# A change to a kernel

A Trainium2 kernel in raw Bass. Each change is traced through the code before it is run; then its result is given, and at the end why.

## The inputs

From the reference program:

~~~python
D_MODEL = 2048
BATCH = 1
SEQ = 256
DEPTH = 1
HEAD_DIM = 64
N_MIX_HEADS = D_MODEL // HEAD_DIM
A_HEADS = 3 * N_MIX_HEADS // 8
B_GROUPS = N_MIX_HEADS // 4
C_HEADS = N_MIX_HEADS - A_HEADS - B_GROUPS
A_WIDTH = A_HEADS * HEAD_DIM
B_WIDTH = B_GROUPS * HEAD_DIM
C_WIDTH = C_HEADS * HEAD_DIM
D_MIX = A_WIDTH + B_WIDTH + C_WIDTH
DILATED_PATTERNS = ((128, 1), (512, 4), (2048, 16))
BLOCK = 128
REL_BUCKETS = 32
REL_MAX_DISTANCE = 2048
CHUNK = 128
W_LORA = 64
A_LORA = 64
G_LORA = 256
C_LORA = W_LORA + A_LORA + G_LORA
C_IN_COLS = 3 * C_WIDTH + C_LORA
RWKV_GN_EPS = 64e-5
MEM_TOKENS = 256
MEM_HEADS = 4
MEM_HEAD_DIM = 128
MEM_INNER = MEM_HEADS * MEM_HEAD_DIM
D_FF = 5632
CONV_WIDTH = 3
IN_COLS = 3 * A_WIDTH + 2 * B_WIDTH + C_IN_COLS
NORM_EPS = 1e-6
NEG_INF = -1e30
DEPTH_2 = 2
HEAD_DIM_2 = 128
WINDOW = 128
RMS_EPS = 1e-6
NEG_INF_2 = -1e30
SWA_HEADS = 8
SWA_KV_HEADS = 2
SWA_WIDTH = SWA_HEADS * HEAD_DIM_2
SWA_KV_WIDTH = SWA_KV_HEADS * HEAD_DIM_2
def setup_inputs(seed=0):
    out = dict(first_inputs(seed))
    for name, value in second_inputs(seed + 1).items():
        if name != "x":
            out[name + "_2"] = value
    return out
def setup_inputs(seed=0):
    import zlib
    import numpy as np
    out = dict(_drawn_inputs(seed))
    spreads = {}
    factors = {'rwkv_a0': 3.366,
     'rwkv_k_k': 8.0,
     'rwkv_ln_bias': 8.0,
     'ffn_conv_b': 7.701,
     'norm_g_2': 8.0,
     'swa_sink_2': 8.0,
     'mla_q_norm_2': 8.0,
     'mla_w_uq_2': 3.237,
     'mla_kv_norm_2': 8.0,
     'diff_lambda_2': 2.766,
     'diff_subln_2': 8.0,
     'final_norm_2': 2.865}
    for name, (base, spread) in spreads.items():
        noise = np.random.default_rng([zlib.crc32(name.encode()), seed]).standard_normal(out[name].shape)
        drawn = base * np.exp(spread * noise) if base else spread * noise
        out[name] = jnp.asarray(drawn.astype(out[name].dtype))
    for name, factor in factors.items():
        out[name] = (out[name] * factor).astype(out[name].dtype)
    return out
~~~

## The kernel

This version passes the check below. Parts that the changes do not touch are left out, as marked.

~~~python
from contextlib import ExitStack
import math
import numpy as np
import concourse.bass as bass
from concourse import mybir
F32 = mybir.dt.float32
F32R = mybir.dt.float32r
I32 = mybir.dt.int32
ALU = mybir.AluOpType
ACT = mybir.ActivationFunctionType
AX = mybir.AxisListType
P = 128
S = 256
TB = S // P
D = 2048
KB = D // P
HD = 64
A_H, B_G, C_H = 12, 8, 12
A_W, B_W, C_W = A_H * HD, B_G * HD, C_H * HD
CB = C_W // P
M_H, M_D = 4, 128
M_I = M_H * M_D
D_FF = 5632
FB = D_FF // P
REL = 32
EPS, GN_EPS = 1e-6, 64e-5
NEG = -1e30
BIG = 1e30
LAYERS = 2
Z_COLS = 3 * A_W + 2 * B_W + 3 * C_W + 384
W2_COLS = 5824
L2_HALF = 32
PARAM_BLOCKS = [("g_mix", 16), ("g_mem", 16), ("g_ffn", 16), ("g_src", 16), ("g_l0", 16), ("g_l1", 16),
# ... lines 34 to 39 left out
N_PARAM = _n
class Program:
    ENGINES = ("pe", "act", "dve", "pool", "sp")
    def __init__(self, nc, ctx):
        self.queue = {e: [] for e in self.ENGINES}
        self.done = {e: ctx.enter_context(nc.semaphore(f"done_{e}")) for e in self.ENGINES}
        self.count = dict.fromkeys(self.ENGINES, 0)
        self.dma_sems = {}
        self.nc, self.ctx = nc, ctx
    def wait(self, engine, *after):
        for token in flat(after):
            self.queue[engine].append(lambda e, i, t=token: e.wait_ge(t[0], t[1]))
    def do(self, engine, fn, *after):
        self.wait(engine, *after)
        self.count[engine] += 1
        self.queue[engine].append(lambda e, i: fn(e).then_inc(self.done[engine], 1))
        return (self.done[engine], self.count[engine])
    def quiet(self, engine, fn, *after):
        self.wait(engine, *after)
        self.queue[engine].append(lambda e, i: fn(e))
    def dma(self, engine, out, in_, name, *after):
        if name not in self.dma_sems:
            self.dma_sems[name] = [self.ctx.enter_context(self.nc.semaphore(name)), 0]
        entry = self.dma_sems[name]
        entry[1] += 16
        self.wait(engine, *after)
        self.queue[engine].append(lambda e, i: e.dma_start(out, in_).then_inc(entry[0], 16))
        return (entry[0], entry[1])
    def all_done(self):
        return [(self.done[e], self.count[e]) for e in self.ENGINES if self.count[e]]
    def loop(self, n, bodies):
        for engine, body in bodies.items():
            def run(e, _i, body=body):
                with e.Fori(0, n) as i:
                    body(e, i)
            self.queue[engine].append(run)
    def once(self, i, bodies):
        for engine, body in bodies.items():
            self.queue[engine].append(lambda e, _i, body=body: body(e, i))
def flat(x):
    for t in x:
        if t is None:
            continue
        if isinstance(t, tuple) and len(t) == 2 and isinstance(t[1], int):
            yield t
        else:
            yield from flat(t)
def hybrid_two_blocks(nc, I, out):
    with ExitStack() as ctx:
        def sb(name, shape, dt=F32):
            return ctx.enter_context(nc.sbuf_tensor(name, shape, dt))
        prog = Program(nc, ctx)
        do, quiet, dma, wait = prog.do, prog.quiet, prog.dma, prog.wait
        base = -(-nc.sbuf_base // 32) * 32
        h_hi = sb("h_hi", [P, KB, S], F32R)
# ... lines 95 to 101 left out
        ARENA = 22400
        arena = sb("arena", [P, ARENA])
# ... lines 104 to 107 left out
        PS = ctx.enter_context(nc.psum_tensor("PS", [P, 8, 512], F32))
        def view(t, at, dims):
            n = int(np.prod(dims))
            v = t[:, at:at + n]
            if len(dims) == 1:
                return v
            names = "abcd"[:len(dims)]
            return v.rearrange(f"p ({' '.join(names)}) -> p {' '.join(names)}",
                               **{c: d for c, d in zip(names[1:], dims[1:])})
        def sp_(at, *dims):
            return view(spare, at, dims)
        def ar(at, *dims):
            return view(arena, at, dims)
        def sd(at, *dims):
            return view(side, at, dims)
        def par(name, k=0):
            return params[:, PARAM_AT[name] + k:PARAM_AT[name] + k + 1]
        def bcast(name, at, n):
            return bass.AP(I[name].tensor, at, [[0, P], [1, n]])
        small_at = [0]
        def col(n):
            a = small_at[0]
            small_at[0] += n
            assert small_at[0] <= 512
            return small[:, a:a + n]
        sem = {n: ctx.enter_context(nc.semaphore(n)) for n in
# ... lines 134 to 136 left out
        right_landed = [ctx.enter_context(nc.semaphore(f"right_landed{j}")) for j in range(4)]
        LO_CREDIT, UNIT_CREDIT, EVAC_CREDIT = 4, 2, 2
        state = {"unit": 0, "group": 0, "left": None}
        def load_unit(e, U, slot, dst_dims, src):
            e.wait_ge(sem["lo_made"], U + 1)
            dst = raw[:, slot, :dst_dims[0] * dst_dims[1]].rearrange("p (k n) -> p k n", k=dst_dims[0])
            if isinstance(src, tuple):
                half = dst_dims[1] // 2
                e.dma_start(dst[:, :, half:], src[1]).then_inc(right_landed[slot], 16)
                dst, src = dst[:, :, :half], src[0]
            e.dma_start(dst, src).then_inc(landed[slot], 16)
        def split_hi(e, U, quad, slot, n):
            e.wait_ge(landed[slot], quad * 16 + 16)
            e.wait_ge(sem["unit_used"], U + 1)
            e.activation(w_hi[:, slot % 2, :n], raw[:, slot, :n], ACT.Copy).then_inc(sem["hi_made"], 1)
        def split_lo(e, U, slot, n):
            e.wait_ge(sem["hi_made"], U + 1)
            e.tensor_tensor(w_lo[:, slot % 2, :n], raw[:, slot, :n],
                            w_hi[:, slot % 2, :n].bitcast(F32), ALU.subtract).then_inc(sem["lo_made"], 1)
        def three_pass(e, ps, l_hi, l_lo, r_hi, r_lo, start, stop, skip=False):
            e.matmul(ps, l_hi, r_hi, start=start, stop=False, skip_group_check=skip)
            e.matmul(ps, l_hi, r_lo, start=False, stop=False, skip_group_check=skip)
            return e.matmul(ps, l_lo, r_hi, start=False, stop=stop, skip_group_check=skip)
        def products(name, src, n_groups, evac_act, evac_dve, tok_cols=None, ch_cols=None, n_cols=512,
# ... lines 161 to 170 left out
            def group(g, parity, U, quad, first_slot):
                bank = [2 * parity, 2 * parity + 1]
                def sp(e):
                    for j in range(units):
                        load_unit(e, U + j, (first_slot + j) % 4, (kb_per_unit, n_cols), src(g, j))
                def act(e, j):
                    if halves:
                        e.wait_ge(right_landed[j], g * 16 + 16)
                    split_hi(e, U + j, quad, (first_slot + j) % 4, n)
                def dve(e, j):
                    split_lo(e, U + j, (first_slot + j) % 4, n)
                def pe(e, js=range(units)):
# ... lines 183 to 185 left out
                    for j in js:
# ... lines 187 to 204 left out
                        if ch_cols:
                            c0, w = ch_cols
                            for c in range(w // P):
                                for k in range(kb_per_unit):
# ... lines 209 to 211 left out
                                    last = three_pass(e, o, wh[:, k, ws], wl[:, k, ws], h_hi[:, kk, :],
                                                      h_lo[:, kk, :], kk == 0 and c % 2 == 0,
                                                      kk == units * kb_per_unit - 1, True)
                        last.then_inc(sem["unit_used"], 1)
                def evac(e, which):
                    e.wait_ge(sem["unit_used"], UNIT_CREDIT + U + units)
                    fn, b = (evac_act, 0) if which == "act" else (evac_dve, 1)
                    fn(e, g, parity if finish else PS[:, bank[b], :]).then_inc(sem[which + "_evac"], 1)
                def end(e, which):
                    if finish:
                        finish[which](e, g, parity)
                return {"sp": sp, "act": act, "dve": dve, "pe": pe, "evac": evac, "end": end}
            def at(g):
                U = U0 + units * g
                return group(g, (G0 + g) % 2, U, U // 4, U % 4)
            def splitter(which):
                def one(e, g, grp, prev):
                    for j in range(units):
                        grp[which](e, j)
                        if j == min(1, units - 1) and prev is not None:
                            prev["evac"](e, which)
                    if prev is not None:
                        prev["end"](e, which)
                return one
# ... lines 236 to 256 left out
            else:
# ... lines 258 to 263 left out
                def body(engine):
                    def run(e, i):
                        for k in range(2):
                            g = i * 2 + (1 + k)
                            U = i * (2 * units) + (U0 + units * (1 + k))
# ... lines 269 to 294 left out
        def w_cols(w, col0, stride=512, n_cols=512):
            v = w.rearrange("(k p) n -> p k n", p=P)
            return lambda g, j: v[:, 4 * j:4 * j + 4, bass.ds(g * stride + col0, n_cols)]
        def evac_pair(dst_a, dst_b):
            def act(e, g, bank):
                d = dst_a(g)
                return e.activation(d, bank[:, :_n(d)], ACT.Copy)
            def dve(e, g, bank):
                d = dst_b(g)
                return e.tensor_copy(d, bank[:, :_n(d)])
            return act, dve
        def _n(ap):
            return int(np.prod(ap.shape[1:]))
        def to_tokens(dst, col0):
            return evac_pair(lambda g: dst[:, 0, bass.ds(g * 512 + col0, 512)],
                             lambda g: dst[:, 1, bass.ds(g * 512 + col0, 512)])
        def to_channels(at, blk0):
            return evac_pair(lambda g: arena[:, bass.ds(g * 1024 + (at + blk0 * S), 512)],
                             lambda g: arena[:, bass.ds(g * 1024 + (at + blk0 * S + 512), 512)])
# ... lines 314 to 316 left out
        def next_bank():
            b = 4 + bank_turn[0] % 4
            bank_turn[0] += 1
            return b
        def fence_banks():
            f = prog.all_done()
            for b in work_bank_free:
                work_bank_free[b] = list(f)
            return f
        lanes = [dict(bank=2 * n, tbank=2 * n + 1, s=sp_(1024 * n, 512), p=sp_(1024 * n + 512, 512),
                      stat=(col(2), col(2), col(2)), free=[]) for n in range(4)]
        def side_by_side(*jobs):
            while jobs:
                jobs = [job for job in jobs if next(job, "end") != "end"]
                yield
        def run_lanes(jobs, on=lanes):
            jobs = list(jobs)
            running = [(lane, None) for lane in on]
            while running:
                nxt = []
                for lane, job in running:
                    if job is None:
                        if not jobs:
                            continue
                        job = jobs.pop(0)(lane)
                    nxt.append((lane, None if next(job, "end") == "end" else job))
                running = nxt
        def rstd_of(ssq, out_col, width, eps, n, after):
            t = do("dve", lambda e: e.tensor_scalar(out_col, ssq, 1.0 / width, eps, ALU.mult, ALU.add), after)
            t = do("dve", lambda e: e.reciprocal(out_col, out_col), t)
            return do("act", lambda e: e.activation(out_col, out_col, ACT.Sqrt), t)
        def sum_squares(src, junk, after, psum=False):
            ssq = col(2)
            if psum:
                return ssq, [do("act", lambda e, t=t: e.activation(junk(t), src(t), ACT.Square,
                                                                   accum_out=ssq[:, t:t + 1]), after)
                             for t in range(TB)]
            a = do("act", lambda e: e.activation(junk(0), src(0), ACT.Square, accum_out=ssq[:, 0:1]), after)
            b = do("dve", lambda e: e.scalar_tensor_tensor(out=junk(1), in0=src(1), scalar=1.0, in1=src(1),
                                                           op0=ALU.mult, op1=ALU.mult,
                                                           accum_out=ssq[:, 1:2]), after)
            return ssq, [a, b]
        def to_h(src, gain, after, n_blocks=KB, dst=None):
# ... lines 360 to 392 left out
        def norm_to_h(src, scaled, gain, after):
            ssq, t = sum_squares(lambda t: src[:, t, :], lambda t: scaled[:, t, :], after)
            rstd = col(2)
            t = rstd_of(ssq, rstd, D, EPS, 2, t)
            out_t = []
            for tb in range(TB):
                out_t.append(do("dve", lambda e, tb=tb: e.tensor_scalar(
                    scaled[:, tb, :], src[:, tb, :], rstd[:, tb:tb + 1], None, ALU.mult), t))
            return to_h(scaled, gain, [out_t, after])
        def add_normed(y, g_bcast, junk, after, psum=False):
            ssq, t = sum_squares(y, junk, after, psum)
            rstd = col(2)
            t = rstd_of(ssq, rstd, D, EPS, 2, t)
            last = []
            for tb in range(TB):
                a = do("dve", lambda e, tb=tb: e.scalar_tensor_tensor(
                    out=junk(tb), in0=y(tb), scalar=rstd[:, tb:tb + 1], in1=g_bcast, op0=ALU.mult,
                    op1=ALU.mult), t)
                last.append(do("dve", lambda e, tb=tb: e.tensor_tensor(
                    x[:, tb, :], x[:, tb, :], junk(tb), ALU.add), a))
            return last
        Z_QK, Z_V, Z_B, Z_C = 0, 3072, 4608, 6656
        CAT = 12032
        K_MEM, V_MEM = 16128, 17152
        HANKEL = 18176
        GAINS = 20352
# ... lines 419 to 425 left out
        for engine, name, n in (("sp", "lo_made", LO_CREDIT), ("pe", "unit_used", UNIT_CREDIT),
                                ("act", "act_evac", EVAC_CREDIT), ("dve", "dve_evac", EVAC_CREDIT)):
            prog.queue[engine].append(lambda e, i, s=sem[name], n=n: e.sem_inc(s, n))
        TBL, ONEHOT, WROW = 21248, 21264, 21648
# ... lines 430 to 452 left out
        def vb(t):
            def f(e, g, bank):
                if t == 0:
                    e.activation(z_v[:, t, 512:768], bank[:, 0:256], ACT.Copy)
                    return e.activation(z_b[:, t, 0:256], bank[:, 256:512], ACT.Copy)
                e.tensor_copy(z_v[:, t, 512:768], bank[:, 0:256])
                return e.tensor_copy(z_b[:, t, 0:256], bank[:, 256:512])
            return f
# ... lines 461 to 473 left out
        vt = cat[:, :, A_W + B_W:]
        def shift(k0, k1, turn):
            diff, z = ar(CAT + (A_W + B_W) * turn, k1 - k0, S), zc[:, k0:k1, :]
            t1 = do("dve", lambda e: e.tensor_tensor(diff[:, :, 1:], z[:, :, :S - 1], z[:, :, 1:], ALU.subtract),
                    t_c_out, t_shift)
            t2 = do("dve", lambda e: e.tensor_scalar(diff[:, :, 0:1], z[:, :, 0:1], -1.0, None, ALU.mult))
            yield
            for k in range(k0, k1):
                t = do("dve", lambda e, k=k: e.scalar_tensor_tensor(
                    out=zc[:, k, :], in0=diff[:, k - k0, :], scalar=par("mu", k), in1=zc[:, k, :],
                    op0=ALU.mult, op1=ALU.add), t1, t2)
            t_shift[:] = [t]
            yield
# ... lines 487 to 501 left out
        def prepare_c():
            for turn, k0 in enumerate((18, 15, 12, 0, 3, 6, 9)):
                yield from shift(k0, k0 + 3, turn % 2)
            t_act.append(do("act", lambda e: e.activation(zc[0:HD, 18, :], zc[0:HD, 18, :], ACT.Tanh), t_shift))
            t_act.append(do("act", lambda e: e.activation(zc[:, 19:21, :], zc[:, 19:21, :], ACT.Sigmoid), t_shift))
            yield
            for n in range(CB // 2):
                yield from v_to_tokens(n, next_bank())
        SW, SBIAS = 21248, 22272
# ... lines 511 to 513 left out
        t_sg = dma("act", ln_gain, bcast("sgu_norm_gain", 0, B_W), "sgu_in", t_h)
        def norm_part(c0, w, junk, after):
            ssq, t = sum_squares(lambda t_: cat[:, t_, c0:c0 + w], junk, after)
            rstd = col(2)
            t = rstd_of(ssq, rstd, w, EPS, 2, t)
            return [do("dve", lambda e, t_=t_: e.tensor_scalar(
                cat[:, t_, c0:c0 + w], cat[:, t_, c0:c0 + w], rstd[:, t_:t_ + 1], None, ALU.mult), t)
                for t_ in range(TB)]
# ... lines 522 to 566 left out
        def mix_groups(n, b, wt, after):
# ... lines 568 to 585 left out
            yield
        t_shift, t_act, t_v, t_b_out = [], [], [], []
        fill = prepare_c()
        t_b_out += products("b1", w_cols(w_in, 3 * A_W + 256), 1, *to_tokens(z_b, 256), tok_cols=(0, 512), more=True,
                            rolled=False, fill=fill)
        fill = side_by_side(fill, spatial_gating())
        products("qk", w_cols(w_in, 0), 3, *to_channels(Z_QK, 0), ch_cols=(0, 512), more=True, rolled=False,
                 fill=fill)
        t_z = products("v0", w_cols(w_in, 2 * A_W), 1, *to_tokens(z_v, 0), tok_cols=(0, 512), rolled=False,
                       fill=fill)
        for _ in fill:
            pass
        t_tanh, t_sig = t_act
        zqk = ar(Z_QK, 12, S)
        def dilated_head(h, lane):
            rows = slice(HD * (h % 2), HD * (h % 2) + HD)
            bank, tbank, free = lane["bank"], lane["tbank"], lane["free"]
            p_, pt_ = lane["p"][:, 0:384], lane["s"][:, 0:384]
            nm, den, _ = lane["stat"]
            blk, kblk = zqk[:, h // 2, :], zqk[:, 6 + h // 2, :]
            wait("pe", t_z, t_hankel, free)
            for t_, (o, w) in enumerate(((0, P), (P, S))):
                quiet("pe", lambda e, t_=t_, o=o, w=w: e.matmul(
                    PS[:, bank, o:o + w], blk[rows, t_ * P:(t_ + 1) * P], kblk[rows, 0:w], start=True, stop=False))
                t_s = do("pe", lambda e, o=o, w=w: e.matmul(
                    PS[:, bank, o:o + w], exch[:, :], hankel[:, h, S - w:S], start=False, stop=True))
            yield
            t1 = do("dve", lambda e: e.tensor_reduce(nm[:, 0:1], PS[:, bank, 0:P], AX.X, ALU.max), t_s, free)
            t2 = do("dve", lambda e: e.tensor_reduce(nm[:, 1:2], PS[:, bank, P:384], AX.X, ALU.max))
            t3 = do("dve", lambda e: e.tensor_scalar(nm, nm, -0.125, None, ALU.mult), t1, t2)
            t_e = [do("act", lambda e, t_=t_, o=o, w=w: e.activation(
                p_[:, o:o + w], PS[:, bank, o:o + w], ACT.Exp, bias=nm[:, t_:t_ + 1], scale=0.125,
                accum_out=den[:, t_:t_ + 1]), t3, free) for t_, (o, w) in enumerate(((0, P), (P, S)))]
            yield
            wait("pe", t_e)
            for o in range(3):
                fn = lambda e, o=o: e.transpose(PS[:, tbank, o * P:(o + 1) * P], p_[:, o * P:(o + 1) * P], ident[:, :])
                t_t = do("pe", fn) if o == 2 else quiet("pe", fn)
            yield
            t_r = do("dve", lambda e: e.reciprocal(den, den), t_e)
            t_c = do("act", lambda e: e.activation(pt_, PS[:, tbank, 0:384], ACT.Copy), t_t)
            yield
            wait("pe", t_c)
            vp = slice((h // 2) * P, (h // 2) * P + P)
            quiet("pe", lambda e: e.matmul(PS[:, bank, 0:P], pt_[:, 0:P], z_v[:, 0, vp], start=True, stop=True))
            quiet("pe", lambda e: e.matmul(PS[:, bank, P:2 * P], pt_[:, P:2 * P], z_v[:, 0, vp], start=True, stop=False))
            t_o = do("pe", lambda e: e.matmul(PS[:, bank, P:2 * P], pt_[:, 2 * P:3 * P], z_v[:, 1, vp], start=False,
                                              stop=True))
            yield
            done = [do("dve", lambda e, t_=t_: e.tensor_scalar(
                cat[:, t_, h * HD:(h + 1) * HD], PS[:, bank, t_ * P + (h % 2) * HD:t_ * P + (h % 2) * HD + HD],
                den[:, t_:t_ + 1], None, ALU.mult), t_o, t_r) for t_ in range(TB)]
            lane["free"] = [t_o, t_c, done]
        f = fence_banks()
        for lane in lanes:
            lane["free"] = [t_z, f]
        run_lanes([lambda lane, h=h: dilated_head(h, lane) for h in range(A_H)])
        fence_banks()
        t_a = norm_part(0, A_W, lambda t_: sd(t_ * 4096, A_W), prog.all_done())
        fence = prog.all_done()
        wait("sp", fence)
        LORA, GUP = 18176, 18944
        MASKS, YT = 0, 3332
        LE = 21056
        dma("sp", arena[0:HD, LORA:LORA + C_W], I["rwkv_w_up"][0], "lora_in")
        dma("sp", arena[HD:P, LORA:LORA + C_W], I["rwkv_a_up"][0], "lora_in")
        dma("sp", ar(GUP, 2, C_W), I["rwkv_g_up"][0].rearrange("(k p) n -> p k n", p=P), "lora_in")
        dma("sp", ar(MASKS, 1282), I["masks"], "lora_in")
        t_lora = dma("sp", arena[:, 1284:1796].bitcast(I32), I["pair_mask"], "lora_in")
        level_mask = lambda l: ar(MASKS + P * l, P)
        level0_t = ar(MASKS + 7 * P, P)
        head_sum = ar(MASKS + 8 * P, P)
        head_two = ar(MASKS + 9 * P, 2)
        pair_mask = arena[:, 1284:1796].bitcast(I32)
        all_ones = ar(MASKS + 9 * P + 2, P)
        yt = ar(YT, TB, C_W)
        one_minus_ka, bonus = col(CB), col(2 * C_H)
        t_ka = do("dve", lambda e: e.tensor_scalar(one_minus_ka, params[:, PARAM_AT["k_a"]:PARAM_AT["k_a"] + CB],
                                                   -1.0, 1.0, ALU.mult, ALU.add), fence)
        bonus3 = bonus.rearrange("p (t h) -> p t h", t=TB)
        RATE = math.exp(-0.5)
        sets = [dict(mats=sd(0, 4, 4, P), kk=sd(2048, S), a=sd(2304, S), bt=sd(2560, S), r=sd(2816, 2, P),
                     sa=sd(3072, 2, P), s1=sd(3328, HD), X=sd(3392, 4, P), XT=sd(3904, 4, P), U=sd(4416, 4, P),
                     banks=(4, 5), L=ar(LE, S), E=ar(LE + S, S)),
                dict(mats=sd(4928, 4, 4, P), kk=sd(6976, S), a=sd(7232, S), bt=sd(7488, S),
                     r=ar(20480, 2, P), sa=ar(20736, 2, P), s1=sd(7744, HD), X=ar(4868, 4, P), XT=ar(5380, 4, P),
                     U=ar(5892, 4, P), banks=(6, 7), L=ar(LE + 2 * S, S), E=ar(LE + 3 * S, S)),
                dict(mats=sp_(0, 4, 4, P), kk=sp_(2048, S), a=sp_(2304, S), bt=sp_(2560, S), r=sp_(2816, 2, P),
                     sa=sp_(3072, 2, P), s1=sp_(3328, HD), X=sp_(3392, 4, P), XT=sp_(3904, 4, P), U=sp_(4416, 4, P),
                     banks=(0, 1), L=sp_(4928, S), E=sp_(5184, S))]
        fence = prog.all_done()
        for st in sets:
            st["zeroed"] = do("pool", lambda e, m=st["mats"]: e.memset(m, 0.0), fence)
            st["free"] = []
        bc4 = lambda m: m.unsqueeze(1).to_broadcast([P, 4, P])
        cols2 = {}
        def rwkv_block(b, st):
            A, B = st["banks"]
            mats, X, XT, U, kk, a, L, E = (st[n] for n in ("mats", "X", "XT", "U", "kk", "a", "L", "E"))
            bt, R, SA, S1 = st["bt"], st["r"], st["sa"], st["s1"]
            r, k = zc[:, b, :], zc[:, CB + b, :]
            u0, u1 = U[:, 0:2, :].rearrange("p i t -> p (i t)"), U[:, 2:4, :].rearrange("p i t -> p (i t)")
            bs = slice(b * P, (b + 1) * P)
            free = st["free"]
            t = do("pe", lambda e: e.matmul(PS[:, A, 0:S], arena[0:HD, LORA + b * P:LORA + (b + 1) * P],
                                           zc[0:HD, 18, :], start=True, stop=True), t_lora, t_tanh, free)
            t = do("pe", lambda e: e.matmul(PS[:, A, S:2 * S], arena[HD:P, LORA + b * P:LORA + (b + 1) * P],
                                            zc[HD:P, 18, :], start=True, stop=True), t)
# ... lines 694 to 774 left out
            for l in range(1, 7):
                for i in range(4):
                    fn = lambda e, i=i: e.matmul(psA[:, i, :], mats[:, i, 0, :], X[:, i, :], start=True, stop=True)
                    if i == 0:
                        wait("pe", t_x_, t_xt)
                    t = do("pe", fn) if i == 3 else quiet("pe", fn)
                yield
                t_u = do("dve", lambda e, l=l: e.tensor_tensor(U, psA, bc4(level_mask(l)), ALU.mult), t, t_al)
                wait("pe", t_u, t_b_read)
                for i in range(4):
                    fn = lambda e, i=i: e.matmul(psA[:, i, :], U[:, i, :], XT[:, i, :], start=True, stop=True)
                    t = do("pe", fn) if i == 3 else quiet("pe", fn)
                if l < 6:
                    for i in range(4):
                        fn = lambda e, i=i: e.matmul(psB[:, i, :], XT[:, i, :], U[:, i, :], start=True, stop=True)
                        t2 = do("pe", fn) if i == 3 else quiet("pe", fn)
                yield
                if l < 6:
                    t_x_ = do("dve", lambda e: e.tensor_tensor(X, X, psB, ALU.add), t2)
                    t_b_read = [t_x_]
                t_xt = do("dve", lambda e: e.tensor_tensor(XT, XT, psA, ALU.add), t, t2 if l < 6 else None)
            def solve(c, t_state):
                for h in range(2):
                    i, hs = 2 * c + h, slice(b * P + h * HD, b * P + (h + 1) * HD)
                    last = c == 0
                    fn = lambda e, i=i, hs=hs, h=h, last=last: e.matmul(
                        PS[:, B, h * HD:(h + 1) * HD], mats[:, i, 2, :], vt[:, c, hs], start=True, stop=last)
                    if h == 0:
                        wait("pe", t_v, t_b_read, t_state)
                    t = do("pe", fn, t if h else None)
                    if c == 1:
                        rows = slice(HD * h, HD * h + HD)
                        t = do("pe", lambda e, h=h, rows=rows: e.matmul(
                            PS[:, B, h * HD:(h + 1) * HD], kk[rows, P:2 * P], S1[rows, :], start=False, stop=True), t)
                t = do("act", lambda e: e.activation(R[:, c, :], PS[:, B, 0:P], ACT.Copy, scale=-1.0), t, free)
                for h in range(2):
                    fn = lambda e, h=h: e.matmul(PS[:, A, h * HD:(h + 1) * HD], XT[:, 2 * c + h, :],
                                                 R[:, c, h * HD:(h + 1) * HD], start=True, stop=True)
                    t = do("pe", fn, t, t_xt)
                return do("dve", lambda e: e.tensor_copy(SA[:, c, :], PS[:, A, 0:P]), t, free)
            t_sa0 = solve(0, [])
            yield
            quiet("pe", lambda e: e.matmul(PS[:, B, 0:P], bt[:, 0:P], SA[:, 0, :], start=True, stop=False),
                  t_sa0, t_bt)
            t = do("pe", lambda e: e.matmul(PS[:, B, 0:P], bt[:, P:2 * P], vt[:, 0, bs], start=False, stop=True))
            t_st = [do("act", lambda e, h=h: e.activation(
                S1[HD * h:HD * h + HD, :], PS[HD * h:HD * h + HD, B, HD * h:HD * h + HD], ACT.Copy,
                scale=end[HD * h:HD * h + HD, :]), t, t_end) for h in range(2)]
            yield
            t_sa1 = solve(1, t_st)
            yield
            wait("pe", t_sa1)
            for i in range(4):
                c, h = i // 2, i % 2
                rows, hs, o = slice(HD * h, HD * h + HD), slice(h * HD, (h + 1) * HD), PS[:, B, i * HD:(i + 1) * HD]
                vs = slice(b * P + h * HD, b * P + (h + 1) * HD)
                t = do("pe", lambda e, i=i, c=c, hs=hs, o=o: e.matmul(o, mats[:, i, 1, :], SA[:, c, hs], start=True,
                                                                  stop=False), t if i == 3 else None)
                t = do("pe", lambda e, i=i, c=c, vs=vs, o=o: e.matmul(o, mats[:, i, 3, :], vt[:, c, vs],
                                                                      start=False, stop=c == 0))
                if c:
                    t = do("pe", lambda e, rows=rows, o=o: e.matmul(o, r[rows, P:2 * P], S1[rows, :],
                                                                    start=False, stop=True), t)
            t = do("act", lambda e: e.activation(yt[:, :, bs], PS[:, B, 0:2 * P].rearrange(
                "p (c n) -> p c n", c=TB), ACT.Copy), t)
            st["free"] = [t, t_sa1, t_end]
            yield
        run_lanes([lambda st, b=b: rwkv_block(b, st) for b in range(CB)], on=sets)
        fence = fence_banks()
        LNG, LNB = 1536, 2304
        dma("sp", sd(LNG, C_W), bcast("rwkv_ln_gain", 0, C_W), "ln_in", fence)
        t_ln = dma("sp", sd(LNB, C_W), bcast("rwkv_ln_bias", 0, C_W), "ln_in")
        NH = TB * C_H
        y3, tmp3 = ar(YT, NH, HD), sd(0, NH, HD)
        over = lambda c: c.unsqueeze(2).to_broadcast([P, NH, HD])
        y_mean, y_var = col(NH), col(NH)
        t = do("dve", lambda e: e.tensor_reduce(y_mean, y3, AX.X, ALU.add), fence)
        t = do("dve", lambda e: e.tensor_scalar(y_mean, y_mean, 1.0 / HD, None, ALU.mult), t)
        t_y = do("dve", lambda e: e.tensor_tensor(y3, y3, over(y_mean), ALU.subtract), t)
# ... lines 854 to 856 left out
        t = do("dve", lambda e: e.tensor_tensor(y3, y3, over(y_var), ALU.mult), t)
        yv, tmpv = ar(YT, TB, C_W), sd(0, TB, C_W)
        rep = lambda a: sd(a, C_W).unsqueeze(1).to_broadcast([P, TB, C_W])
        t = do("dve", lambda e: e.tensor_tensor(yv, yv, rep(LNG), ALU.mult), t, t_ln)
        t = do("dve", lambda e: e.tensor_tensor(yv, yv, rep(LNB), ALU.add), t)
        by_head = lambda a: a.rearrange("p t (h n) -> p t h n", h=C_H)
        t2 = do("dve", lambda e: e.tensor_tensor(
            by_head(tmpv), by_head(vt), bonus3.unsqueeze(3).to_broadcast([P, TB, C_H, HD]), ALU.mult))
        t = do("dve", lambda e: e.tensor_tensor(yv, yv, tmpv, ALU.add), t, t2)
        gup = ar(GUP, 2, C_W)
        HC = C_W // 2
        wait("pe", fence)
        for t_ in range(TB):
            for n in range(2):
                for k in range(2):
                    fn = lambda e, t_=t_, n=n, k=k: e.matmul(
                        PS[:, 4 + 2 * t_ + n, 0:HC], zc[:, 19 + k, t_ * P:(t_ + 1) * P],
                        gup[:, k, n * HC:(n + 1) * HC], start=k == 0, stop=k == 1)
                    t_g = do("pe", fn) if k else quiet("pe", fn)
        for t_ in range(TB):
            for n in range(2):
                t_c = do("dve", lambda e, t_=t_, n=n: e.tensor_tensor(
                    cat[:, t_, A_W + B_W + n * HC:A_W + B_W + (n + 1) * HC], yv[:, t_, n * HC:(n + 1) * HC],
                    PS[:, 4 + 2 * t_ + n, 0:HC], ALU.mult), t, t_g)
        fence = fence_banks()
        t_gain = dma("sp", gains, bcast("sandwich_gains", 1 * D, D), "gains_in", fence)
        def mix_gain(k):
            return par("attn_gain", k) if k < 6 else par("sgu_gain", k - 6) if k < 10 else 1.0
# ... lines 885 to 888 left out
        t_xn = add_normed(lambda t: y[:, t, :], gains, lambda t: cat[:, t, :], [t_y, t_gain])
        def attend(n, pairs, scale, v, put, bias=None, sink=None, after=()):
            def head(h, lane):
                s_, p_ = lane["s"], lane["p"]
                bank, tbank, free = lane["bank"], lane["tbank"], lane["free"]
                nm, den, ex = lane["stat"]
                wait("pe", after, free)
                ops = pairs(h)
                for t_ in range(TB):
# ... lines 898 to 947 left out
        def put_in(dst):
            return lambda h, t_, ps, rden, after: do("dve", lambda e: e.tensor_scalar(
                dst[:, t_, h * P:(h + 1) * P], ps, rden, None, ALU.mult), after)
# ... lines 951 to 955 left out
        fence = attend(M_H, lambda h: [(q_mem[:, h, :], k_mem[:, h, :])], M_D ** -0.5,
                       lambda h: v_mem[:, :, h * P:(h + 1) * P], put_in(o_mem), after=[t_q, fence_banks()])
# ... lines 958 to 964 left out
        CONV = 16128
        conv = ar(CONV, 2, 4, S)
        ff = {n: ctx.enter_context(nc.semaphore(n)) for n in ("taps", "gelu_made", "gated")}
        GATED_CREDIT = 2
        prog.queue["dve"].append(lambda e, i: e.sem_inc(ff["gated"], GATED_CREDIT))
        G0 = state["group"]
        def channel(name, g, half, c, j=0):
            at_ = PARAM_AT[name] + (j * 2 + half) * FB + c
            return params[:, bass.ds(g * 2 + at_, 1)]
        def up_act(e, g, parity):
            e.wait_ge(ff["gated"], g + 1)
            for m in range(4):
                half, c = m // 2, m % 2
                last = e.activation(conv[:, parity, m, :], PS[:, 2 * parity + half, c * S:(c + 1) * S], ACT.Identity,
                                    scale=channel("conv_w", g, half, c, 2), bias=channel("conv_b", g, half, c))
            return last
        def up_dve(e, g, parity):
            e.wait_ge(sem["act_evac"], EVAC_CREDIT + G0 + g + 1)
            for back in (1, 2):
# ... lines 984 to 991 left out
                if back == 1:
                    last.then_inc(ff["taps"], 1)
            return last
        def gate_act(e, g, parity):
            e.wait_ge(sem["dve_evac"], EVAC_CREDIT + G0 + g + 1)
            e.activation(conv[:, parity, 0:2, :], conv[:, parity, 0:2, :], ACT.Gelu_apprx_tanh)\
             .then_inc(ff["gelu_made"], 1)
        def gate_dve(e, g, parity):
            e.wait_ge(ff["gelu_made"], g + 1)
            flat2 = lambda a: a.rearrange("p c n -> p (c n)")
            e.tensor_tensor(act_ff[:, bass.ds(g * (2 * S), 2 * S)], flat2(conv[:, parity, 0:2, :]),
                            flat2(conv[:, parity, 2:4, :]), ALU.mult).then_inc(ff["gated"], 1)
# ... lines 1004 to 1012 left out
        state["unit"] += FB
        def down(q, quad, U, first, final):
            def sp(e):
                for j in range(4):
                    load_unit(e, U + j, j, (1, 2048), w_down[:, bass.ds(q * 4 + j, 1), :])
            def rows(j):
                return act_ff[:, bass.ds(q * (4 * S) + j * S, S)]
            def act(e):
                for j in range(4):
                    e.wait_ge(sem["unit_used"], U + j + 1)
                    e.activation(h_hi[:, j % 2, :], rows(j), ACT.Copy).then_inc(ff_hi, 1)
                    split_hi(e, U + j, quad, j, 2048)
            def dve(e):
                for j in range(4):
                    e.wait_ge(ff_hi, q * 4 + j + 1)
                    e.tensor_tensor(h_lo[:, j % 2, :], rows(j), h_hi[:, j % 2, :].bitcast(F32), ALU.subtract)\
                     .then_inc(ff_lo, 1)
                    split_lo(e, U + j, j, 2048)
            def pe(e):
                for j in range(4):
                    s = j % 2
                    e.wait_ge(ff_lo, q * 4 + j + 1)
                    e.wait_ge(sem["lo_made"], LO_CREDIT + U + j + 1)
                    for t in range(TB):
                        for n in range(4):
                            ws = slice(n * 512, (n + 1) * 512)
                            last = three_pass(e, PS[:, 4 * t + n, :], h_hi[:, s, t * P:(t + 1) * P],
                                              h_lo[:, s, t * P:(t + 1) * P], w_hi[:, s, ws], w_lo[:, s, ws],
                                              first and j == 0, final and j == 3)
                    last.then_inc(sem["unit_used"], 1)
            return {"sp": sp, "act": act, "dve": dve, "pe": pe}
        ff_hi, ff_lo = (ctx.enter_context(nc.semaphore(n)) for n in ("ff_hi", "ff_lo"))
        fence = fence_banks()
        wait("act", t_u, t_gated)
        wait("dve", t_u, t_gated)
        wait("pe", t_u, fence)
        NQ = FB // 4
        for q, rolled in ((0, False), (1, True), (NQ - 1, False)):
# ... lines 1051 to 1060 left out
        fence = fence_banks()
        ZT, ZTOK = 0, 4608
        NT_COLS = 3520
        zt2, ztok = ar(ZT, 18, S), ar(ZTOK, TB, NT_COLS)
        W_UQ, W_UKV, DIST, DISTM = 16128, 18432, 20480, 20992
        SINK, LAM, SUBLN, TRIG, INV, POS = 21504, 21512, 21768, 21896, 22024, 22056
# ... lines 1067 to 1070 left out
        for t_ in range(TB):
            dma("sp", pos_i[:, S + t_:S + t_ + 1], bass.AP(I["positions_2"].tensor, t_ * P, [[1, P], [1, 1]]),
                "pos_in")
# ... lines 1074 to 1103 left out
        AV, AG, CQ, CKV, KR, BG, CV, CG = 0, 256, 1280, 1664, 1920, 1984, 2496, 3008
        MQ, MK, MV, QRT, KRT, CQT, CKVT = 3072, 4096, 5120, 6144, 6656, 6912, 7680
        slopes = lambda n: [2.0 ** (-8.0 * (i + 1) / n) for i in range(n)]
        t_prev = [t_xn]
        def second_layer(layer, t_prev):
# ... lines 1109 to 1131 left out
            SC = P ** -0.5
# ... lines 1133 to 1160 left out
            QR, ROT, TMP = 0, 640, 1408
# ... lines 1162 to 1239 left out
            def put_diff(j, t_, ps, rden, after):
                h, second = j // 2, j % 2
                d = cat[:, t_, 1536 + h * P:1536 + (h + 1) * P]
                if not second:
                    return do("dve", lambda e: e.tensor_scalar(d, ps, rden, None, ALU.mult), after)
                t = do("dve", lambda e: e.tensor_tensor(rden, rden, neg_lam, ALU.mult), after, t_lam)
                return do("dve", lambda e: e.scalar_tensor_tensor(out=d, in0=ps, scalar=rden, in1=d, op0=ALU.mult,
                                                                  op1=ALU.add), t)
            DSC = 64 ** -0.5
# ... lines 1249 to 1252 left out
            NV = TB * 4
# ... lines 1254 to 1274 left out
            def add_rows(e, g, bank):
                xs = x[:, 1, bass.ds(g * 512, 512)]
                return e.tensor_tensor(xs, xs, bank, ALU.add)
# ... lines 1278 to 1283 left out
        FG = 4096
# ... lines 1285 to 1289 left out
        for t_ in range(TB):
# ... lines 1291 to 1297 left out
        for name, deco in (("sp", block.sync), ("pe", block.tensor), ("act", block.scalar),
                           ("dve", block.vector), ("pool", block.gpsimd)):
            def run(e, name=name):
                for f in prog.queue[name]:
                    f(e, 0)
            deco(run)
_DIRECT = ["x", "mem", "rel_bias_table", "sandwich_gains", "w_in", "w_out", "sgu_norm_gain", "sgu_w",
# ... lines 1305 to 1322 left out
    masks = np.zeros((P, 1282), np.float32)
# ... lines 1324 to 1338 left out
def kernel(**inputs):
# ... lines 1340 to 1352 left out
    for name, v in laid.items():
        v = np.ascontiguousarray(v)
        arrays[f"in_{name}"] = v
        aps[name] = nc.dram_tensor(f"in_{name}", v.shape, mybir.dt.from_np(v.dtype), kind="ExternalInput").ap()
    aps["scratch"] = nc.dram_tensor("bias_rows", (A_H, 384), F32, kind="Internal").ap()
    out = nc.dram_tensor("out_0", (1, S, D), F32, kind="ExternalOutput").ap()
# ... lines 1359 to 1362 left out
~~~

## The check

Each version is built for the chip and then run in the instruction-level simulator with its race detector on. The run must end, and the outputs must be finite and agree with the reference within bounds. A version can fail by a data race, a semaphore race, a deadlock, NaN or inf, wrong values, a read of memory that it has not written, or a refusal by the build. The simulator fills memory that was never written with NaN and refuses most reads of bytes that still belong to an earlier tile.

## Change 1, to the kernel above

~~~diff
--- before.py
+++ after.py
@@ -597,6 +597,36 @@
             pass
         t_tanh, t_sig = t_act
         zqk = ar(Z_QK, 12, S)
+        LORA, GUP = 4608, 18176
+        MASKS, PAIR = 6144, 7426
+        YT, LE = 3072, 20736
+        fence = prog.all_done()
+        wait("sp", t_z, fence)
+        dma("sp", arena[0:HD, LORA:LORA + C_W], I["rwkv_w_up"][0], "lora_in")
+        dma("sp", arena[HD:P, LORA:LORA + C_W], I["rwkv_a_up"][0], "lora_in")
+        dma("sp", sp_(MASKS, 1282), I["masks"], "lora_in")
+        t_lora = dma("sp", sp_(PAIR, 512).bitcast(I32), I["pair_mask"], "lora_in")
+        level_mask = lambda l: sp_(MASKS + P * l, P)
+        level0_t = sp_(MASKS + 7 * P, P)
+        head_sum = sp_(MASKS + 8 * P, P)
+        head_two = sp_(MASKS + 9 * P, 2)
+        all_ones = sp_(MASKS + 9 * P + 2, P)
+        pair_mask = sp_(PAIR, 512).bitcast(I32)
+        def rwkv_lane(banks, mem, mats, r=None, sa=None, s1=None, solve=None, le=None):
+            at_, first = mem
+            return dict(banks=banks, mats=mats, kk=at_(first, S), a=at_(first + S, S), bt=at_(first + 2 * S, S),
+                        r=r[0](r[1], 2, P), sa=sa[0](sa[1], 2, P), s1=s1[0](s1[1], P),
+                        X=solve[0](solve[1], 4, P), XT=solve[0](solve[1] + 512, 4, P),
+                        U=solve[0](solve[1] + 1024, 4, P), L=le[0](le[1], S), E=le[0](le[1] + S, S), free=[])
+        sets = [rwkv_lane((4, 5), (sd, 2048), sd(0, 4, 4, P), r=(sd, 2816), sa=(sd, 3072), s1=(sd, 3328),
+                          solve=(sd, 3456), le=(ar, LE)),
+                rwkv_lane((6, 7), (sd, 7040), sd(4992, 4, 4, P), r=(ar, 20224), sa=(ar, 20480), s1=(sd, 7808),
+                          solve=(ar, 0), le=(ar, LE + 512)),
+                rwkv_lane((0, 1), (sp_, 0), sp_(4096, 4, 4, P), r=(sp_, 768), sa=(sp_, 1024), s1=(ar, 5376),
+                          solve=(sp_, 1280), le=(sp_, 2816))]
+        for st in sets:
+            do("pool", lambda e, m=st["s1"]: e.memset(m, 0.0), t_z, fence)
+            st["zeroed"] = do("pool", lambda e, m=st["mats"]: e.memset(m, 0.0))
         def dilated_head(h, lane):
             rows = slice(HD * (h % 2), HD * (h % 2) + HD)
             bank, tbank, free = lane["bank"], lane["tbank"], lane["free"]
@@ -640,43 +670,15 @@
         for lane in lanes:
             lane["free"] = [t_z, f]
         run_lanes([lambda lane, h=h: dilated_head(h, lane) for h in range(A_H)])
-        fence_banks()
-        t_a = norm_part(0, A_W, lambda t_: sd(t_ * 4096, A_W), prog.all_done())
-        fence = prog.all_done()
-        wait("sp", fence)
-        LORA, GUP = 18176, 18944
-        MASKS, YT = 0, 3332
-        LE = 21056
-        dma("sp", arena[0:HD, LORA:LORA + C_W], I["rwkv_w_up"][0], "lora_in")
-        dma("sp", arena[HD:P, LORA:LORA + C_W], I["rwkv_a_up"][0], "lora_in")
-        dma("sp", ar(GUP, 2, C_W), I["rwkv_g_up"][0].rearrange("(k p) n -> p k n", p=P), "lora_in")
-        dma("sp", ar(MASKS, 1282), I["masks"], "lora_in")
-        t_lora = dma("sp", arena[:, 1284:1796].bitcast(I32), I["pair_mask"], "lora_in")
-        level_mask = lambda l: ar(MASKS + P * l, P)
-        level0_t = ar(MASKS + 7 * P, P)
-        head_sum = ar(MASKS + 8 * P, P)
-        head_two = ar(MASKS + 9 * P, 2)
-        pair_mask = arena[:, 1284:1796].bitcast(I32)
-        all_ones = ar(MASKS + 9 * P + 2, P)
+        fence = fence_banks()
+        dma("sp", ar(GUP, 2, C_W), I["rwkv_g_up"][0].rearrange("(k p) n -> p k n", p=P), "g_up_in", fence)
+        norm_part(0, A_W, lambda t_: ar(1536 + t_ * A_W, A_W), fence)
         yt = ar(YT, TB, C_W)
         one_minus_ka, bonus = col(CB), col(2 * C_H)
         t_ka = do("dve", lambda e: e.tensor_scalar(one_minus_ka, params[:, PARAM_AT["k_a"]:PARAM_AT["k_a"] + CB],
                                                    -1.0, 1.0, ALU.mult, ALU.add), fence)
         bonus3 = bonus.rearrange("p (t h) -> p t h", t=TB)
         RATE = math.exp(-0.5)
-        sets = [dict(mats=sd(0, 4, 4, P), kk=sd(2048, S), a=sd(2304, S), bt=sd(2560, S), r=sd(2816, 2, P),
-                     sa=sd(3072, 2, P), s1=sd(3328, HD), X=sd(3392, 4, P), XT=sd(3904, 4, P), U=sd(4416, 4, P),
-                     banks=(4, 5), L=ar(LE, S), E=ar(LE + S, S)),
-                dict(mats=sd(4928, 4, 4, P), kk=sd(6976, S), a=sd(7232, S), bt=sd(7488, S),
-                     r=ar(20480, 2, P), sa=ar(20736, 2, P), s1=sd(7744, HD), X=ar(4868, 4, P), XT=ar(5380, 4, P),
-                     U=ar(5892, 4, P), banks=(6, 7), L=ar(LE + 2 * S, S), E=ar(LE + 3 * S, S)),
-                dict(mats=sp_(0, 4, 4, P), kk=sp_(2048, S), a=sp_(2304, S), bt=sp_(2560, S), r=sp_(2816, 2, P),
-                     sa=sp_(3072, 2, P), s1=sp_(3328, HD), X=sp_(3392, 4, P), XT=sp_(3904, 4, P), U=sp_(4416, 4, P),
-                     banks=(0, 1), L=sp_(4928, S), E=sp_(5184, S))]
-        fence = prog.all_done()
-        for st in sets:
-            st["zeroed"] = do("pool", lambda e, m=st["mats"]: e.memset(m, 0.0), fence)
-            st["free"] = []
         bc4 = lambda m: m.unsqueeze(1).to_broadcast([P, 4, P])
         cols2 = {}
         def rwkv_block(b, st):
@@ -793,52 +795,50 @@
                     t_x_ = do("dve", lambda e: e.tensor_tensor(X, X, psB, ALU.add), t2)
                     t_b_read = [t_x_]
                 t_xt = do("dve", lambda e: e.tensor_tensor(XT, XT, psA, ALU.add), t, t2 if l < 6 else None)
-            def solve(c, t_state):
+            def own(bank, c=0):
+                return PS[:, bank, :].rearrange("p (q n) -> p q n", n=HD)[:, 4 * c:4 * c + 4:3, :]
+            two = lambda ap: ap.rearrange("p (h n) -> p h n", h=2)
+            def solve(c, t_state, t_free):
+                wait("pe", t_v, t_free, t_state, st["zeroed"])
                 for h in range(2):
-                    i, hs = 2 * c + h, slice(b * P + h * HD, b * P + (h + 1) * HD)
-                    last = c == 0
-                    fn = lambda e, i=i, hs=hs, h=h, last=last: e.matmul(
-                        PS[:, B, h * HD:(h + 1) * HD], mats[:, i, 2, :], vt[:, c, hs], start=True, stop=last)
-                    if h == 0:
-                        wait("pe", t_v, t_b_read, t_state)
-                    t = do("pe", fn, t if h else None)
-                    if c == 1:
-                        rows = slice(HD * h, HD * h + HD)
-                        t = do("pe", lambda e, h=h, rows=rows: e.matmul(
-                            PS[:, B, h * HD:(h + 1) * HD], kk[rows, P:2 * P], S1[rows, :], start=False, stop=True), t)
-                t = do("act", lambda e: e.activation(R[:, c, :], PS[:, B, 0:P], ACT.Copy, scale=-1.0), t, free)
+                    o = PS[:, B, h * P:(h + 1) * P]
+                    fn = lambda e, o=o, h=h: e.matmul(o, mats[:, 2 * c + h, 2, :], vt[:, c, bs], start=True, stop=c == 0)
+                    t = do("pe", fn) if h and not c else quiet("pe", fn)
+                    if c:
+                        fn = lambda e, o=o: e.matmul(o, kk[:, P:2 * P], S1, start=False, stop=True)
+                        t = do("pe", fn) if h else quiet("pe", fn)
+                t = do("act", lambda e: e.activation(two(R[:, c, :]), own(B), ACT.Copy, scale=-1.0), t, free)
+                wait("pe", t, t_xt)
                 for h in range(2):
-                    fn = lambda e, h=h: e.matmul(PS[:, A, h * HD:(h + 1) * HD], XT[:, 2 * c + h, :],
-                                                 R[:, c, h * HD:(h + 1) * HD], start=True, stop=True)
-                    t = do("pe", fn, t, t_xt)
-                return do("dve", lambda e: e.tensor_copy(SA[:, c, :], PS[:, A, 0:P]), t, free)
-            t_sa0 = solve(0, [])
+                    fn = lambda e, h=h: e.matmul(PS[:, A, h * P:(h + 1) * P], XT[:, 2 * c + h, :], R[:, c, :],
+                                                 start=True, stop=True)
+                    t = do("pe", fn) if h else quiet("pe", fn)
+                return do("dve", lambda e: e.tensor_copy(two(SA[:, c, :]), own(A)), t, free)
+            t_sa0 = solve(0, [], t_b_read)
             yield
             quiet("pe", lambda e: e.matmul(PS[:, B, 0:P], bt[:, 0:P], SA[:, 0, :], start=True, stop=False),
                   t_sa0, t_bt)
             t = do("pe", lambda e: e.matmul(PS[:, B, 0:P], bt[:, P:2 * P], vt[:, 0, bs], start=False, stop=True))
             t_st = [do("act", lambda e, h=h: e.activation(
-                S1[HD * h:HD * h + HD, :], PS[HD * h:HD * h + HD, B, HD * h:HD * h + HD], ACT.Copy,
-                scale=end[HD * h:HD * h + HD, :]), t, t_end) for h in range(2)]
-            yield
-            t_sa1 = solve(1, t_st)
+                S1[HD * h:HD * h + HD, HD * h:HD * h + HD], PS[HD * h:HD * h + HD, B, HD * h:HD * h + HD], ACT.Copy,
+                scale=end[HD * h:HD * h + HD, :]), t, t_end, st["zeroed"]) for h in range(2)]
+            yield
+            t_sa1 = solve(1, t_st, [])
             yield
             wait("pe", t_sa1)
             for i in range(4):
-                c, h = i // 2, i % 2
-                rows, hs, o = slice(HD * h, HD * h + HD), slice(h * HD, (h + 1) * HD), PS[:, B, i * HD:(i + 1) * HD]
-                vs = slice(b * P + h * HD, b * P + (h + 1) * HD)
-                t = do("pe", lambda e, i=i, c=c, hs=hs, o=o: e.matmul(o, mats[:, i, 1, :], SA[:, c, hs], start=True,
-                                                                  stop=False), t if i == 3 else None)
-                t = do("pe", lambda e, i=i, c=c, vs=vs, o=o: e.matmul(o, mats[:, i, 3, :], vt[:, c, vs],
-                                                                      start=False, stop=c == 0))
+                c, o = i // 2, PS[:, B, i * P:(i + 1) * P]
+                quiet("pe", lambda e, i=i, c=c, o=o: e.matmul(o, mats[:, i, 1, :], SA[:, c, :], start=True, stop=False))
+                fn = lambda e, i=i, c=c, o=o: e.matmul(o, mats[:, i, 3, :], vt[:, c, bs], start=False, stop=c == 0)
+                quiet("pe", fn)
                 if c:
-                    t = do("pe", lambda e, rows=rows, o=o: e.matmul(o, r[rows, P:2 * P], S1[rows, :],
-                                                                    start=False, stop=True), t)
-            t = do("act", lambda e: e.activation(yt[:, :, bs], PS[:, B, 0:2 * P].rearrange(
-                "p (c n) -> p c n", c=TB), ACT.Copy), t)
+                    fn = lambda e, o=o: e.matmul(o, r[:, P:2 * P], S1, start=False, stop=True)
+                    t = do("pe", fn) if i == 3 else quiet("pe", fn)
+            t = [do("act", lambda e, c=c: e.activation(two(yt[:, c, bs]), own(B, c), ACT.Copy), t) for c in range(TB)]
             st["free"] = [t, t_sa1, t_end]
             yield
+        for st in sets:
+            st["free"] = [fence]
         run_lanes([lambda st, b=b: rwkv_block(b, st) for b in range(CB)], on=sets)
         fence = fence_banks()
         LNG, LNB = 1536, 2304
~~~

### Trace

1. The hunks in order.
   - Hunk 1, before `dilated_head`: rwkv constants move. `LORA` is arena 4608..5376, `MASKS` spare 6144..7426, `PAIR` spare 7426..7938. `rwkv_lane` builds three sets whose `s1` is now P wide. Pool memsets `s1` and `mats`. Semaphore `lora_in` now has four DMAs.
   - Hunk 2, after the dilated heads: the old loads, sets and memsets go. `rwkv_g_up` loads to arena 18176 under a new semaphore `g_up_in`. `norm_part` junk moves to arena 1536..3072, and `t_a` is dropped.
   - Hunk 3: `solve` and the output matmuls become 128 wide in banks A and B, with `own` picking columns; the `S1` write goes to its two diagonal blocks. `st["free"]` becomes `[fence]` before `run_lanes`.

2. Do the early loads and memsets touch anything the dilated heads use? The heads read `zqk` (arena 0..3072), `z_v` (from 3072; the next region begins at 4608), `hankel` (from 18176) and lane memory `sp_(1024 * n, 512)` plus 512, hence spare 0..4096. The early writes are arena 4608..5376, `s1` at arena 5376..5504, spare 4096..6144 (`mats`), spare 6144..7938 and side regions. None meets the heads' printed operands. The sizes of `spare` and `side` are in left-out lines, so their ends cannot be summed.

3. Arena 4608..6656 held `z_b`. Its readers sit in `spatial_gating`, partly left out, but `for _ in fill: pass` drains that generator before `fence = prog.all_done()`. The SP loads follow `wait("sp", t_z, fence)`, and the first memset takes `t_z, fence`. Pool's later memsets queue behind that wait. Reuse of `z_b` closes on those two waits.

4. Does `st["zeroed"]` cover the `s1` memset, whose token is thrown away? Both memsets increment `done["pool"]`, and the `mats` token is a higher count. Every earlier Pool increment is needed to reach it, so both memsets have completed. This closes whatever order the cores finish in.

5. Side overlaps. Set 0: `mats` 0..2048, `kk`/`a`/`bt` 2048..2816, `r` ..3072, `sa` ..3328, `s1` 3328..3456, solve 3456..4992. Set 1: `mats` 4992..7040, `kk` to `bt` 7040..7808, `s1` 7808..7936. Set 2 in spare: 0..768, `r` ..1024, `sa` ..1280, solve 1280..2816, `le` 2816..3328, `mats` from 4096. Arena: set 1's solve 0..1536, junk 1536..3072, `yt` 3072..4608, `r` 20224..20480, `sa` ..20736, `LE` 20736..21760, `GUP` 18176..19712. All disjoint.

6. Regions freed by the dilated heads are written after `fence = fence_banks()`: `norm_part` takes `fence`, the `GUP` DMA takes `fence`, and `st["free"] = [fence]` is set. Lines 694 to 774, where `L`, `E`, `kk` and others are first written, are left out, so their individual waits cannot be read; their printed first PE matmul does take `free`.

7. Is `own` right? Bank columns split into eight runs of 64; `4*c:4*c+4:3` with c = 0 gives runs 0 and 3, columns 0..64 and 192..256. Head 0's product is at 0..128, head 1's at 128..256, so these are each head's own half. With c = 1, runs 4 and 7 pick the same from 256..512. Shapes are [P, 2, 64], matching `two(...)`.

8. Full-row contraction: `kk[:, P:2 * P]` against `S1` sums both heads' rows. `S1` is block diagonal: off blocks are zero from the memset and only `S1[HD*h.., HD*h..]` is rewritten. Column block h therefore gets only head h's rows. The same holds for `r[:, P:2 * P]`. Values agree with the old half-row products.

9. PSUM. In `solve(0)`, bank B waits `t_b_read`; bank A waits `t_xt`, the DVE read of `psA`. In `solve(1)`, B is reused after `t_st` (ACT's reads), A after `t_sa0` on the PE queue. The four output products wait `t_sa1`, downstream of ACT's B read. In each column range the start matmul is followed by its own accumulation before the next range begins, so one group's bit clearing does not break another; finished data stays, as the Trainium skill's PSUM page says bits, not data, are cleared.

10. The removed waits. Formerly `rwkv_g_up` was in `lora_in`, third of five loads, and `t_lora` demanded all five; PE waited on `t_lora` in `rwkv_block`. Now the line is `dma("sp", ar(GUP, 2, C_W), ..., "g_up_in", fence)` with its result discarded. Who waits on `g_up_in`? `t_lora` counts only `lora_in`, 4 × 16 = 64, and those DMAs precede the heads.

11. The reader is the unchanged block: `wait("pe", fence)`, then matmuls with `gup[:, k, n * HC:(n + 1) * HC]`. That `fence` is `fence_banks()`, which returns `prog.all_done()`: only `(self.done[e], self.count[e])`. `dma` never touches `count`; it increments `entry[0]`. So neither that fence nor any later one contains `g_up_in`.

12. Could another path order it? The `ln_in` DMAs follow on SP, but `t_ln` is waited by DVE for `rep(LNG)`, and PE's gate matmuls do not wait on that DVE result. The Trainium skill's DMA page says completion is not FIFO per issuing engine and that a completion semaphore is the ordering available. Left-out lines could reach the semaphore only through `prog.dma_sems`, since no token name exists; the printed lines show no such use.

13. Remaining: `t_a` has no printed reader; left-out lines cannot be checked for one. `pair_mask` and the masks now load before `t_lora`, which PE waits at each block's start.

14. Weighing: layout, zeroing, PSUM order and block-diagonal algebra close. The DMA write of arena 18176..19712 and PE's read of it have no ordering semaphore on any schedule. In time the load would probably land long before, so values may be right, but a race detector judges ordering. The forecast is a data race between the `g_up_in` load and the gate matmuls.

Verdict before the run: it fails with a data race (chance of passing: 6 in 100).

### Result

The version failed with a data race.

~~~text
RaceCondition: Single-core race (core 0)
READ(arena) without proper synchronization with prior op WRITE(arena) that updates g_up_in to 16, but this READ only waited on g_up_in >= 0. The prior op is SDMA packets on HWDGE queue of SP (qSPDynamicHW) engines 0,1,2,3,4,5,6,7,8,9,10,11,12,13,14,15 (#61 on engine 0).
Prior Instruction I-184 :  SP DMACopy wait:S[done_pool]>=8 out=[dt.float32@arena_set+18176:[[22400, 128], [768, 2], [1, 768]]] in=[dt.float32@in_rwkv_g_up_set:[[768, 128], [98304, 2], [1, 768]]] queue=qSPDynamicHW mode=Copy oob_is_err=True cce_op=AluOpType.bypass single_packet=False ant_dge_precooked=True  update:S[g_up_in]+=16
Current Instruction I-4757 :  PE Matmult wait:S[done_pool]>=8 out=[dt.float32@PS_set+2048:[[4096, 128], [1, 384]]] in=[dt.float32@arena_set+18176:[[22400, 128], [1, 384]], dt.float32@arena_set+11520:[[22400, 128], [1, 128]]] start_tensor_calc=True stop_tensor_calc=False tile_size=(128, 128) tile_position=(0, 0) 
~~~

## Trying a fix

Steps 10 to 12 found this. Prior I-184 is the `rwkv_g_up` load at arena 18176, raising `g_up_in` to 16; current I-4757 is PE's `gup` gate matmul, reading 18176 having waited only `g_up_in` >= 0. Its token must reach `wait("pe", fence)`.

~~~diff
--- before.py
+++ after.py
@@ -672,5 +672,5 @@
         run_lanes([lambda lane, h=h: dilated_head(h, lane) for h in range(A_H)])
         fence = fence_banks()
-        dma("sp", ar(GUP, 2, C_W), I["rwkv_g_up"][0].rearrange("(k p) n -> p k n", p=P), "g_up_in", fence)
+        t_g_up = dma("sp", ar(GUP, 2, C_W), I["rwkv_g_up"][0].rearrange("(k p) n -> p k n", p=P), "g_up_in", fence)
         norm_part(0, A_W, lambda t_: ar(1536 + t_ * A_W, A_W), fence)
         yt = ar(YT, TB, C_W)
@@ -866,5 +866,5 @@
         gup = ar(GUP, 2, C_W)
         HC = C_W // 2
-        wait("pe", fence)
+        wait("pe", fence, t_g_up)
         for t_ in range(TB):
             for n in range(2):
~~~

PE waits for `g_up_in` at 16, the full count of its single DMA, before the first gate matmul; later `gup` reads follow on the PE queue. The load depends only on the fence after the dilated heads, so the wait closes no cycle. No space or count changes. The remaining risk is a later race or wrong values that the first stop hid, likely small, since the block-diagonal algebra and the PSUM order hold in the printed lines. Chance of passing: 88 in 100.

The patched version passed the check.

The run confirms that PE's wait on `t_g_up` closes the race that the check reported; it was not run on a chip. The patch cures the fault: the gate matmuls need that load, so no needless order is added and no part of the change is given up. The printed lines show no second place to mend.

## Why change 1 failed

The deciding rule is the Trainium skill's DMA page's: a DMA's completion semaphore at its full count is the ordering an author has. Before the change the `rwkv_g_up` load shared `lora_in`, so `t_lora`, at 5 × 16 = 80, covered it through the PE's wait in `rwkv_block`.

On a chip nothing orders the read after the load, so stale weights are possible; as all of the rwkv blocks run in between, the load would likely land first (not run).

The trace in hindsight. The forecast was right, by the right cause. Steps 10 to 12 decided it and hold: the message and the passing run bear them out.

Recounted: the side, spare and arena extents in steps 2 and 5, the runs 0, 3 and 4, 7 in step 7, and `GUP` 18176 + 2 × 768 = 19712 all agree.

Steps 2, 3, 6, 9 and 13 lean in part on left-out lines: the sizes of `spare` and `side`, `spatial_gating`, the definitions of `psA` and `psB`, the lines after the first `rwkv_block` matmuls, and readers of `t_a`. Since the patched version differs from the failing one only in the `t_g_up` token and its wait, the check's pass settles those doubts for the simulator only.

To carry over. When a change moves a DMA to a semaphore of its own, list the waits that its old shared semaphore satisfied, and check that every reader is now ordered after a wait on the new token, by its own wait or through another engine's; a fence built from engine counts does not cover a DMA by the counts alone, but it does where work that it counts comes after a wait on that DMA.
